# A change to a kernel

A Trainium2 kernel in Tile for eight cores. Each change is traced through the code before it is run; then its result is given, and at the end why.

## The inputs

From the reference program:

~~~python
D_MODEL = 2048
BATCH = 1
SEQ = 256
DEPTH = 1
GLA_HEADS = 4
GLA_KEY_DIM = D_MODEL // 2
GLA_VALUE_DIM = D_MODEL
GLA_HEAD_K = GLA_KEY_DIM // GLA_HEADS
GLA_HEAD_V = GLA_VALUE_DIM // GLA_HEADS
GK_RANK = 16
GATE_LOGIT_NORMALIZER = 16.0
CHUNK = 64
CONV_WIDTH = D_MODEL
CONV_K = 3
FFN_HIDDEN = ((8 * D_MODEL + 3 * 256 - 1) // (3 * 256)) * 256
EPS = 1e-6
IN_SPLITS = [
    GLA_KEY_DIM,
    GLA_KEY_DIM,
    GLA_VALUE_DIM,
    GLA_VALUE_DIM,
    GK_RANK,
    CONV_WIDTH,
    CONV_WIDTH,
    CONV_WIDTH,
    D_MODEL,
    D_MODEL,
]
IN_COLS = int(sum(IN_SPLITS))
SPLIT_IDX = [int(i) for i in np.cumsum(IN_SPLITS)[:-1]]
kernel_name = "hybrid_gla_shortconv_gated_merge"
_drawn_inputs = setup_float32
def setup_float32(seed: int = 0) -> dict:
    key = jax.random.key(0)
    ks = jax.random.split(key, 12)
    f32 = jnp.float32
    nrm = lambda k, shape, scale: jax.random.normal(k, shape, f32) * scale
    return {
        "x": nrm(ks[0], (BATCH, SEQ, D_MODEL), 1.0),
        "mix_norm_w": 1.0 + nrm(ks[1], (DEPTH, D_MODEL), 0.02),
        "w_in": nrm(ks[2], (DEPTH, D_MODEL, IN_COLS), D_MODEL ** -0.5),
        "w_gk_up": nrm(ks[3], (DEPTH, GK_RANK, GLA_KEY_DIM), GK_RANK ** -0.5),
        "b_gk_up": nrm(ks[4], (DEPTH, GLA_KEY_DIM), 0.1),
        "gla_norm_w": 1.0 + nrm(ks[5], (DEPTH, GLA_HEAD_V), 0.02),
        "conv_w": nrm(ks[6], (DEPTH, CONV_K, CONV_WIDTH), CONV_K ** -0.5),
        "w_out": nrm(ks[7], (DEPTH, D_MODEL, D_MODEL), D_MODEL ** -0.5),
        "ffn_norm_w": 1.0 + nrm(ks[8], (DEPTH, D_MODEL), 0.02),
        "w_gate_up": nrm(ks[9], (DEPTH, D_MODEL, 2 * FFN_HIDDEN), D_MODEL ** -0.5),
        "w_down": nrm(ks[10], (DEPTH, FFN_HIDDEN, D_MODEL), FFN_HIDDEN ** -0.5),
        "final_norm_w": 1.0 + nrm(ks[11], (D_MODEL,), 0.02),
    }
def setup_float32(seed=0):
    import zlib
    import numpy as np
    out = dict(_drawn_inputs(seed))
    spreads = {}
    factors = {'b_gk_up': 4.433, 'gla_norm_w': 8.0, 'ffn_norm_w': 4.424, 'final_norm_w': 2.909}
    for name, (base, spread) in spreads.items():
        noise = np.random.default_rng([zlib.crc32(name.encode()), seed]).standard_normal(out[name].shape)
        drawn = base * np.exp(spread * noise) if base else spread * noise
        out[name] = __import__('jax').numpy.asarray(drawn.astype(out[name].dtype))
    for name, factor in factors.items():
        out[name] = (out[name] * factor).astype(out[name].dtype)
    return out
def setup_inputs():
    return {k: jnp.asarray(v).astype(jnp.bfloat16) for k, v in setup_float32(0).items()}
~~~

## The kernel

This version passes the check below.

~~~python
import numpy as np
import concourse.bass as bass
from concourse import mybir
from concourse.libnrt import PhysicalAddress, get_dma_mask_from_physical, logical_to_physical_core_id
from concourse.masks import make_identity
BF = mybir.dt.bfloat16
F32 = mybir.dt.float32
AF = mybir.ActivationFunctionType
ALU = mybir.AluOpType
ET = mybir.EngineType
EPS = 1e-6
ALL8 = ("core_a", "core_b", "hbm")
def input_shard_spec():
    return {
        "b_gk_up": (None, ("core_a", "core_b")),
        "w_gk_up": (None, None, ("core_a", "core_b")),
        "conv_w": (None, None, ALL8),
        "ffn_norm_w": (None, ALL8),
        "gla_norm_w": (None, "hbm"),
        "final_norm_w": (ALL8,),
        "w_out": (None, None, ALL8),
        "w_down": (None, None, ALL8),
    }
def kernel(tc, ins, outs):
    nc = tc.nc
    out = outs[0]
    x, w_in, w_gu = ins["x"], ins["w_in"], ins["w_gate_up"]
    RG = [list(range(8))]
    mm, act, dve, pool_e, sp = nc.tensor.matmul, nc.scalar.activation, nc.vector, nc.gpsimd, nc.sync
    SYNC = mybir.DependencyInfo(mybir.DependencyClass.Sync, mybir.DependencyReason.DATA)
    sb_cm = tc.sbuf_pool(name="sb", bufs=1)
    ps_cm = tc.psum_pool(name="ps", bufs=1)
    with sb_cm as sb, ps_cm as ps:
        def T(shape, dt, name, tag=None):
            return sb.tile(shape, dt, name=name, tag=tag or name)
        def acc(shape, dt=F32, name="acc"):
            return ps.tile(shape, dt, name=name, tag="acc", bufs=5)
        def sm(shape, dt=F32, name="sm"):
            return ps.tile(shape, dt, name=name, tag="sm", bufs=3)
        scr = T([128, 2, 256], BF, "scr")
        ssr = T([128, 256], BF, "ssr")
        mr0 = T([128, 8, 2, 128], BF, "mr0")
        mr1 = [T([128, 8, 128], BF, f"mr1{b}") for b in range(2)]
        hr = T([128, 2, 2, 8, 128], BF, "hr")
        hsr = T([128, 256], BF, "hsr")
        ar = [T([128, 8, 256], BF, f"ar{c}") for c in range(6)]
        FW = (256, 192, 64)
        fr0 = T([128, 8, 136], F32, "fr0")
        fr1 = T([128, 8, 144], F32, "fr1")
        c1, c2 = 8 + FW[1] // 2, 8 + 128
        fr = [fr0[:, :, 0:129], fr1[:, :, 7:c1], fr1[:, :, c1:c2 + 1]]
        shared = [scr, ssr, mr0, *mr1, hr, hsr, *ar, fr0, fr1]
        NS = 16
        with tc.collective(replica_groups=RG, shared_outs=[s[0:64] if s is ar[5] else s[:] for s in shared], sems=NS) as cc, \
                tc.manual_schedule(engines={ET.PE, ET.Activation, ET.DVE, ET.SP, ET.Pool}):
            sems = list(cc.sems)
            def bcast(dst, src, pat):
                s = sems.pop(0)
                inc = cc.remote_dma_broadcast_einops(dst, src, remote_sem=s, repeat=pat)
                cc.wait_inc(s, inc, acquire=[dst])
            class Several:
                def __init__(self):
                    self.s, self.inc, self.dsts = sems.pop(0), 0, []
                def send(self, dst, src, pat):
                    self.inc += cc.remote_dma_broadcast_einops(dst, src, remote_sem=self.s, repeat=pat)
                    self.dsts.append(dst)
                def wait(self):
                    cc.wait_inc(self.s, self.inc, acquire=self.dsts)
            def sibling(dst, src):
                s = sems.pop(0)
                for arm in tc.SwitchCoreId([ET.Pool], n=256):
                    r = arm.logical % 8
                    to = logical_to_physical_core_id(arm.logical - r + (r ^ 1))
                    pa = PhysicalAddress.from_phys(to)
                    mask = get_dma_mask_from_physical(arm.pa.phys, to)
                    cc.remote_dma_fused([bass.RemoteDMATransfer(
                        dma_engine_mask=mask, srcs=[src], dsts=[bass.Dst(dst, rid=pa.rid, pnc=pa.pnc, write_sem=s.sem)])])
                cc.wait_inc(s, 16, acquire=[dst])
            warm = T([128, 256], BF, "warm")
            dve.memset(warm[:], 0.0)
            wps = acc([128, 256], F32, "wps")
            for i in range(12):
                mm(wps[:], lhsT=warm[:, 0:128], rhs=warm[:], start=True, stop=True)
            X = [T([128, 2048], BF, f"x{t}") for t in range(2)]
            xs = [[X[t][:, h * 1024:(h + 1) * 1024] for h in range(2)] for t in range(2)]
            crow = T([16, 128], BF, "crow")
            nc.scalar.dma_start(out=crow[:], in_=ins["mix_norm_w"][0, :].rearrange("(k p) -> k p", p=128))
            for h in range(2):
                for t in range(2):
                    (sp if h == 0 else nc.scalar).dma_start(out=xs[t][h], in_=x[0, t * 128:(t + 1) * 128, h * 1024:(h + 1) * 1024])
            nc.scalar.preload_act_table_set("natural_log_exp_and_others")
            pid = sp.partition_id()
            vpid = dve.partition_id()
            par = dve.snap(vpid % 2)
            opp = dve.snap(1 - vpid % 2)
            mycol = dve.snap(vpid * 256)
            qkcol = sp.snap((pid % 2) * 1024 + (pid // 2) * 256)
            chain = []
            def wload(dst, src, depth=3, paced=True):
                d = sp.dma_start(out=dst, in_=src)
                if paced:
                    if len(chain) >= depth:
                        tc.add_manual_dep(d.ins, chain[-depth], SYNC, reason="pace")
                    chain.append(d.ins.name)
                return d.ins
            held = {}
            def hold(key, ins_):
                held.setdefault(key, []).append(ins_)
            def release(key, after):
                for i_ in held.pop(key, []):
                    tc.add_manual_dep(i_, after.ins.name, SYNC, reason="hold")
            def kview(w, k0, k1, col):
                return w[0, k0 * 128:k1 * 128, col].rearrange("(k p) n -> p k n", p=128)
            def group(name, col0, n):
                tiles = []
                for i in range(2):
                    tl = T([128, 8, n], BF, f"{name}{i}")
                    wload(tl[:], kview(w_in, i * 8, (i + 1) * 8, bass.ds(pid * n + col0, n)))
                    tiles.append(tl)
                return lambda k, a=0, b=n: tiles[k // 8][:, k % 8, a:b]
            def group1(name, col0, n):
                tl = T([128, 16, n], BF, name)
                for i in range(2):
                    wload(tl[:, i * 8:i * 8 + 8, :], kview(w_in, i * 8, (i + 1) * 8, bass.ds(pid * n + col0, n)))
                return lambda k, a=0, b=n: tl[:, k, a:b]
            wqk = [T([128, 8, 256], BF, f"wqk{i}") for i in range(2)]
            for i in range(4):
                wload(wqk[i // 2][:, (i % 2) * 4:(i % 2) * 4 + 4, :], kview(w_in, i * 4, i * 4 + 4, bass.ds(qkcol, 256)), depth=6)
            def Wqk(k, a, b):
                return wqk[k // 8][:, k % 8, a:b]
            wv = [T([128, 8, 272], BF, f"wv{i}") for i in range(2)]
            for i in range(2):
                wload(wv[i][:, :, 256:272], kview(w_in, i * 8, i * 8 + 8, slice(6144, 6160)), paced=False)
                for j in range(2):
                    k0 = i * 8 + j * 4
                    wload(wv[i][:, j * 4:j * 4 + 4, 0:256], kview(w_in, k0, k0 + 4, bass.ds(pid * 256 + 2048, 256)), depth=6)
            pmf = T([128, 2], F32, "pmf")
            pm_np = np.zeros((8, 128, 2), np.float32)
            for r in range(8):
                for s in range(128):
                    if s % 16 < 2:
                        pm_np[r, s, 0] = float(r // 2 == s // 32)
                        pm_np[r, s, 1] = 1.0
            pm_d = nc.inline_tensor(pm_np)
            wload(pmf[:], pm_d[bass.ds(pid, 1), :, :].rearrange("a s n -> (a s) n"), paced=False)
            Wxc = group("wxc", 10256, 256)
            Wgc = group("wgc", 8208, 256)
            Wmb = group("wmb", 14352, 256)
            Wgb = group("wgb", 6160, 256)
            Wma = group1("wma", 12304, 256)
            Wg = group1("wg", 4096, 256)
            wo = [T([128, 8, 256], BF, f"wo{i}", tag=f"wv{i}") for i in range(2)]
            for i in range(2):
                wload(wo[i][:], kview(ins["w_out"], i * 8, i * 8 + 8, slice(0, 256)))
            gp0 = [T([128, 8, 384], BF, f"gp0{i}", tag=f"wxc{i}") for i in range(2)]
            up0 = [T([128, 8, 384], BF, f"up0{i}", tag=f"wgc{i}") for i in range(2)]
            for i in range(4):
                wload(gp0[i // 2][:, (i % 2) * 4:(i % 2) * 4 + 4, :],
                          kview(w_gu, i * 4, i * 4 + 4, bass.ds(pid * 704, 384)))
            for k0, k1, key in ((0, 2, None), (2, 4, "mg10"), (4, 6, "mg10"), (6, 8, "mg11"), (8, 12, "hr0"), (12, 16, "hr1")):
                d = wload(up0[k0 // 8][:, k0 % 8:k0 % 8 + k1 - k0, :],
                          kview(w_gu, k0, k1, bass.ds(pid * 704 + 5632, 384)), depth=4)
                if key:
                    hold(key, d)
            gu1 = [T([128, 8, 704], BF, f"gu1{i}", tag=["wma", "wg"][i]) for i in range(2)]
            for s_ in range(2):
                for i in range(2):
                    d = wload(gu1[i][:, :, s_ * 384:s_ * 384 + 320], kview(w_gu, i * 8, i * 8 + 8, bass.ds(pid * 704 + s_ * 5632 + 384, 320)))
                    if s_ == 0:
                        hold(["hr1", "hss"][i], d)
            wd = [T([128, 8 if c < 5 else 4, 256], BF, f"wd{c}", tag=["wqk0", "wqk1", "wmb0", "wmb1", "wgb0", "wgb1"][c]) for c in range(6)]
            wdv = ins["w_down"][0, :, :].rearrange("(r f) n -> f r n", r=8)
            for c in (0, 1, 5, 2, 3, 4):
                if c < 5:
                    wload(wd[c][:], wdv[c * 128:c * 128 + 128, :, :])
                else:
                    for b in range(2):
                        wload(wd[5][b * 64:b * 64 + 64, :, :], wdv[640:704, :, :].rearrange("f (a b) n -> b f a n", b=2)[b])
            fnw = ins["final_norm_w"]
            wfb = T([128, 256], BF, "wfb")
            wload(wfb[:], fnw[None, :].broadcast(0, 128) if hasattr(fnw[None, :], "broadcast") else fnw[None, :].to_broadcast([128, 256]))
            ident = T([128, 128], BF, "ident")
            make_identity(nc, ident[:])
            m01 = T([16, 1], F32, "m01")
            dve.tensor_scalar(m01[:], ident[0:16, 0:1], -1.0, None, op0=ALU.add)
            epsb = T([128, 1], F32, "epsb")
            pool_e.memset(epsb[:], EPS)
            crow2 = T([128, 128], BF, "crow2")
            wgk = T([128, 256], BF, "wgk")
            gkl = T([128, 2, 128], BF, "gkl")
            for z in (crow2, wgk, gkl):
                dve.memset(z[:], 0.0)
            ones = T([128, 128], BF, "ones")
            pool_e.memset(ones[:], 1.0)
            pool_e.dma_start(out=wgk[0:16, :], in_=ins["w_gk_up"][0, :, :])
            pool_e.dma_start(out=crow2[0:2, :], in_=ins["b_gk_up"][0, :].rearrange("(k p) -> k p", p=128))
            pool_e.dma_start(out=crow2[2:4, :], in_=ins["gla_norm_w"][0, :].rearrange("(k p) -> k p", p=128))
            pool_e.dma_start(out=crow2[4:10, :], in_=ins["conv_w"][0, :, :].rearrange("j (k p) -> (j k) p", p=128))
            pool_e.dma_start(out=crow2[10:12, :], in_=ins["ffn_norm_w"][0, :].rearrange("(k p) -> k p", p=128))
            zeros = T([128, 256], F32, "zeros")
            pool_e.memset(zeros[:], 0.0)
            cps = sm([128, 16], BF, "cps")
            nc.tensor.transpose(cps[:], crow[:, :], ident[0:16, 0:16])
            cw = T([128, 16], F32, "cw")
            dve.tensor_copy(cw[:], cps[:])
            pm = [T([128, 128], BF, f"pm{i}") for i in range(2)]
            xT = [T([128, 8, 256], BF, f"xT{h}") for h in range(2)]
            xTn = [T([128, 8, 256], BF, f"xTn{h}") for h in range(2)]
            ss = [[T([128, 1], F32, f"ss{t}{h}") for h in range(2)] for t in range(2)]
            junk = T([128, 1024], BF, "junk")
            junk2 = T([128, 1024], BF, "junk2")
            rs = [T([128, 1], F32, f"rs{t}") for t in range(2)]
            def rstd_of(dst, tmp, a, n):
                act(tmp, a, AF.Ln, scale=1.0 / n, bias=epsb[:])
                act(dst, tmp, AF.Exp, scale=-0.5)
            for h in range(2):
                tps = []
                for t in range(2):
                    tp = acc([128, 8, 128], BF, "tpx")
                    for k in range(8):
                        nc.tensor.transpose(tp[:, k, :], X[t][:, h * 1024 + k * 128:h * 1024 + (k + 1) * 128], ident[:])
                    tps.append(tp)
                for k in (0, 4):
                    for t in range(2):
                        if (t, h) != (0, 1) and (t, h, k) != (1, 0, 4):
                            dve.tensor_tensor(xT[h][:, k:k + 4, t * 128:(t + 1) * 128], tps[t][:, k:k + 4, :],
                                              cw[:, h * 8 + k:h * 8 + k + 4, None].to_broadcast([128, 4, 128]), op=ALU.mult)
                        else:
                            for j in range(k, k + 4):
                                act(xT[h][:, j, t * 128:(t + 1) * 128], tps[t][:, j, :], AF.Copy, scale=cw[:, h * 8 + j:h * 8 + j + 1])
            for h in range(2):
                act(junk[:], xs[0][h], AF.Square, accum_out=ss[0][h][:])
                dve.scalar_tensor_tensor(junk2[:], xs[1][h], 1.0, xs[1][h], op0=ALU.mult, op1=ALU.mult,
                                         accum_out=ss[1][h][:])
            dgh = [T([128, 128], BF, f"dgh{t}") for t in range(2)]
            dgl = [T([128, 128], BF, f"dgl{t}") for t in range(2)]
            rtmp = [T([128, 1], F32, f"rtmp{t}") for t in range(2)]
            for t in range(2):
                dve.tensor_tensor(rtmp[t][:], ss[t][0][:], ss[t][1][:], op=ALU.add)
            for t in range(2):
                act(rtmp[t][:], rtmp[t][:], AF.Ln, scale=1.0 / 2048, bias=epsb[:])
            for t in range(2):
                act(rs[t][:], rtmp[t][:], AF.Exp, scale=-0.5)
            for t in range(2):
                dve.tensor_scalar(dgh[t][:], ident[:], rs[t][:], None, op0=ALU.mult)
            for t in range(2):
                dve.scalar_tensor_tensor(dgl[t][:], ident[:], rs[t][:], dgh[t][:], op0=ALU.mult, op1=ALU.subtract)
            def xk(k, a=0, b=256):
                return xTn[k // 8][:, k % 8, a:b]
            def xr(k, a=0, b=256):
                return xT[k // 8][:, k % 8, a:b]
            def colmm(W, a, n=128, t0=0, t1=256, name="pc", xf=None, mid=None):
                p = acc([128, t1 - t0], F32, name)
                for k in range(16):
                    mm(p[:n, :], lhsT=W(k, a, a + n), rhs=(xf or xk)(k, t0, t1), start=(k == 0), stop=(k == 15))
                    if mid and k == 7:
                        mid()
                return p
            def halves(W, name, xf, mid={}):
                p = [acc([128, 256], F32, f"{name}{b}") for b in range(2)]
                n = 0
                for h, b in ((0, 0), (0, 1), (1, 0), (1, 1)):
                    for k in range(h * 8, h * 8 + 8):
                        mm(p[b][:], lhsT=W(k, b * 128, b * 128 + 128), rhs=xf(k), start=(k == 0), stop=(k == 15))
                        n += 1
                        if n in mid:
                            mid[n]()
                return p
            pqk = [acc([128, 256], F32, f"pqk{b}") for b in range(2)]
            for i in range(4):
                for b in range(2):
                    for k in range(i * 4, i * 4 + 4):
                        mm(pqk[b][:], lhsT=Wqk(k, b * 128, b * 128 + 128), rhs=xr(k), start=(k == 0), stop=(k == 15))
            def rms_rows():
                rbp = sm([128, 256], F32, "rbp")
                for t in range(2):
                    mm(rbp[:, t * 128:(t + 1) * 128], lhsT=ones[:], rhs=dgh[t][:], start=True, stop=False)
                    mm(rbp[:, t * 128:(t + 1) * 128], lhsT=ones[:], rhs=dgl[t][:], start=False, stop=True)
                rb = T([128, 256], F32, "rb")
                act(rb[:], rbp[:], AF.Copy)
                qk = T([128, 2, 256], BF, "qk")
                for b in range(2):
                    dve.tensor_tensor(qk[:, b, :], pqk[b][:], rb[:], op=ALU.mult)
                sibling(scr[:], qk[:])
                return rb, qk
            psv = [acc([128, 272], F32, f"psv{t}") for t in range(2)]
            for q_ in range(4):
                if q_ == 3:
                    rb, qk = rms_rows()
                for t in range(2):
                    for k in range(q_ * 4, q_ * 4 + 4):
                        mm(psv[t][:], lhsT=xr(k, t * 128, t * 128 + 128), rhs=wv[k // 8][:, k % 8, :], start=(k == 0), stop=(k == 15))
            pool_e.tensor_tensor(xTn[1][:], xT[1][:], rb[:, None, :].to_broadcast([128, 8, 256]), op=ALU.mult)
            vt = []
            for t in range(2):
                act(gkl[:, t, 0:16], psv[t][:, 256:272], AF.Copy, scale=rs[t][:])
            for t in range(2):
                v = T([128, 256], BF, f"v{t}")
                act(v[:], psv[t][:, 0:256], AF.Copy, scale=rs[t][:])
                vt.append(v)
            dve.tensor_tensor(xTn[0][:], xT[0][:], rb[:, None, :].to_broadcast([128, 8, 256]), op=ALU.mult)
            xo = T([128, 2, 256], BF, "xo")
            for t in range(2):
                dve.tensor_copy(xo[:, t, :], X[t][:, bass.ds(mycol, 256)])
            gkp = sm([128, 256], BF, "gkp")
            gklT = T([128, 256], BF, "gklT")
            cps2 = sm([128, 128], BF, "cps2")
            cw2 = T([128, 12], F32, "cw2")
            psgk = sm([128, 2, 256], F32, "psgk")
            def gk_t():
                for t in range(2):
                    nc.tensor.transpose(gkp[:, t * 128:(t + 1) * 128], gkl[:, t, :], ident[:])
                act(gklT[:], gkp[:], AF.Copy)
                nc.tensor.transpose(cps2[:], crow2[:, :], ident[:])
                act(cw2[:], cps2[:, 0:12], AF.Copy)
            def gk_mm():
                for d in range(2):
                    mm(psgk[:, d, :], lhsT=wgk[:, d * 128:(d + 1) * 128], rhs=gklT[:], start=True, stop=True)
            pxc = halves(Wxc, "pxc", xr, {8: gk_t, 16: gk_mm})
            xc = []
            za = [T([128, 256], F32, f"za{d}") for d in range(2)]
            zm = [T([128, 256], F32, f"zm{d}") for d in range(2)]
            B = [T([128, 256], F32, f"B{d}") for d in range(2)]
            E = T([128, 2, 2, 256], F32, "E")
            pM = T([128, 2], F32, "pM")
            gM = T([128, 2], F32, "gM")
            nb = T([128, 2, 2, 2], F32, "nb")
            for d in range(2):
                act(za[d][:], psgk[:, d, :], AF.Abs, bias=cw2[:, d:d + 1])
            for d in range(2):
                dve.tensor_scalar(zm[d][:], psgk[:, d, :], cw2[:, d:d + 1], 0.0, op0=ALU.add, op1=ALU.min)
            for d in range(2):
                act(za[d][:], za[d][:], AF.Exp, scale=-1.0)
                act(za[d][:], za[d][:], AF.Ln, bias=1.0)
            def mids(d):
                Bm = B[d][:].rearrange("p (c f) -> p c f", c=2)[:, :, 63]
                dve.tensor_scalar(nb[:, 0, d, :], Bm, -1.0 / 16, float(np.log(1.0 / 16)), op0=ALU.mult, op1=ALU.add)
                dve.tensor_scalar(nb[:, 1, d, :], Bm, 1.0 / 16, None, op0=ALU.mult)
                dve.tensor_tensor(pM[:, d:d + 1], B[d][:, 191:192], B[d][:, 63:64], op=ALU.subtract)
            for d in range(2):
                dve.tensor_tensor(zm[d][:], zm[d][:], za[d][:], op=ALU.subtract)
                if d == 1:
                    mids(0)
                dve.tensor_tensor_scan(B[d][:], zm[d][:], zeros[:], 0.0, op0=ALU.add, op1=ALU.add)
            mids(1)
            for d in range(2):
                for s_, sg_ in ((0, 1.0), (1, -1.0)):
                    for c in range(2):
                        act(E[:, s_, d, c * 128:c * 128 + 128], B[d][:, c * 128:c * 128 + 128], AF.Exp, scale=sg_ / 16,
                            bias=nb[:, s_, d, c:c + 1])
                act(gM[:, d:d + 1], pM[:, d:d + 1], AF.Exp, scale=1.0 / 16)
            for b in range(2):
                tt = T([128, 256], F32, f"xc{b}")
                dve.tensor_tensor(tt[:], pxc[b][:], rb[:], op=ALU.mult)
                xc.append(tt)
            u = []
            cv = []
            pgc = halves(Wgc, "pgc", xk)
            def conv(b):
                c1 = T([128, 256], F32, f"cv{b}")
                w0, w1, w2 = (cw2[:, 4 + 2 * j + b:5 + 2 * j + b] for j in range(3))
                dve.tensor_scalar(c1[:], u[b][:], w2, None, op0=ALU.mult)
                dve.scalar_tensor_tensor(c1[:, 1:], u[b][:, :255], w1, c1[:, 1:], op0=ALU.mult, op1=ALU.add)
                dve.scalar_tensor_tensor(c1[:, 2:], u[b][:, :254], w0, c1[:, 2:], op0=ALU.mult, op1=ALU.add)
                cv.append(c1)
            def u_mult():
                for b in range(2):
                    uu = T([128, 256], F32, f"u{b}")
                    dve.tensor_tensor(uu[:], pgc[b][:], xc[b][:], op=ALU.mult)
                    u.append(uu)
            qkd = T([128, 2, 2, 256], BF, "qkd")
            ke = T([128, 2, 128], BF, "ke")
            for i in range(2):
                pool_e.tensor_scalar(pm[i][:], ones[:], pmf[:, i:i + 1], None, op0=ALU.mult)
            for src, slot in ((qk, par), (scr, opp)):
                dve.tensor_tensor(qkd[:, bass.ds(slot, 1), :, :].rearrange("p a d f -> p (a d f)"),
                                  src[:].rearrange("p d f -> p (d f)"),
                                  E[:, bass.ds(slot, 1), :, :].rearrange("p a d f -> p (a d f)"), op=ALU.mult)
            qd, kd = qkd[:, 0], qkd[:, 1]
            for d in range(2):
                dve.tensor_scalar(ke[:, d, :], kd[:, d, 0:128], gM[:, d:d + 1], None, op0=ALU.mult)
            u_mult()
            tmb = []
            psc = sm([128, 384], F32, "psc")
            S = T([128, 384], BF, "S")
            S2 = T([128, 2, 128], BF, "S2")
            def scores():
                for j, (kt, ks, qs) in enumerate(((kd, 0, 0), (kd, 128, 128), (ke, 0, 128))):
                    for d in range(2):
                        mm(psc[:, j * 128:(j + 1) * 128], lhsT=kt[:, d, ks:ks + 128], rhs=qd[:, d, qs:qs + 128],
                           start=(d == 0), stop=(d == 1))
                dve.tensor_copy(S[:], psc[:])
                pool_e.affine_select(S2[:], S[:, 0:256].rearrange("p (a f) -> p a f", a=2), pattern=[[0, 2], [1, 128]],
                                     compare_op=ALU.is_ge, fill=0.0, base=0, channel_multiplier=-1)
                conv(0)
                conv(1)
            pmb = halves(Wmb, "pmb", xk, {16: scores})
            for b in range(2):
                tt = T([128, 256], F32, f"tmb{b}", tag=f"zm{b}")
                act(tt[:], pmb[b][:], AF.Copy)
                tmb.append(tt)
            pso = sm([128, 2, 256], F32, "pso")
            sqo = T([128, 2, 256], BF, "sqo", tag="qk")
            osb = T([128, 2, 256], F32, "osb", tag="junk")
            pss = sm([128, 256], F32, "pss")
            sss = T([16, 256], BF, "sss")
            def hi_lo(dst, p):
                hi = T([16, 256], BF, "hi")
                act(hi[:], p[0:16, :], AF.Copy)
                dve.scalar_tensor_tensor(dst[:], hi[:], m01[:], p[0:16, :], op0=ALU.mult, op1=ALU.add)
            def out_mm():
                for b in range(2):
                    bs = slice(b * 128, b * 128 + 128)
                    mm(pso[:, b, 0:128], lhsT=vt[0][:, bs], rhs=S2[:, 0, :], start=True, stop=True)
                    mm(pso[:, b, 128:256], lhsT=vt[0][:, bs], rhs=S[:, 256:384], start=True, stop=False)
                    mm(pso[:, b, 128:256], lhsT=vt[1][:, bs], rhs=S2[:, 1, :], start=False, stop=True)
                act(sqo[:], pso[:], AF.Square)
                act(osb[:], pso[:], AF.Copy)
            def sum_mm():
                for bb in range(2):
                    mm(pss[:], lhsT=ones[:], rhs=sqo[:, bb, :], start=(bb == 0), stop=(bb == 1))
                hi_lo(sss, pss)
                bcast(ssr[:], sss[:], "R p f -> S (R p) f")
            out_mm()
            pgb = halves(Wgb, "pgb", xk, {7: sum_mm})
            yb = []
            for b in range(2):
                y = T([128, 256], F32, f"yb{b}", tag=f"B{b}")
                dve.tensor_tensor(y[:], pgb[b][:], cv[b][:], op=ALU.mult)
                yb.append(y)
            ya = []
            def gla_norm():
                prs = sm([128, 256], F32, "prs")
                mm(prs[:], lhsT=pm[0][:], rhs=ssr[:], start=True, stop=True)
                ro = T([128, 256], F32, "ro", tag="rb")
                rstd_of(ro[:], ro[:], prs[:], 512)
                nc.scalar.preload_act_table_set("silu_and_others")
                for b in range(2):
                    y = T([128, 256], F32, f"ya{b}", tag=f"xc{b}")
                    dve.scalar_tensor_tensor(y[:], osb[:, b, :], cw2[:, 2 + b:3 + b], ro[:], op0=ALU.mult, op1=ALU.mult)
                    ya.append(y)
            pxo = sm([128, 2, 256], BF, "pxo")
            for t in range(2):
                for b in range(2):
                    nc.tensor.transpose(pxo[:, b, t * 128:(t + 1) * 128], xo[:, t, b * 128:(b + 1) * 128], ident[:])
            xoT = T([128, 2, 256], F32, "xoT", tag="junk2")
            dve.tensor_copy(xoT[:], pxo[:])
            xwT = [T([128, 256], F32, f"xwT{b}", tag=f"za{b}") for b in range(2)]
            wf5 = T([128, 2], F32, "wf5")
            dve.tensor_scalar(wf5[:], cw2[:, 10:12], 0.5, None, op0=ALU.mult)
            for b in range(2):
                dve.tensor_scalar(xwT[b][:], xoT[:, b, :], cw2[:, 10 + b:11 + b], None, op0=ALU.mult)
            mg0 = T([128, 2, 128], BF, "mg0")
            mg1 = [T([128, 128], BF, f"mg1{b}") for b in range(2)]
            def ma_act(b, t, p):
                ta = T([128, 128], F32, f"ta{b}{t}", tag=f"ta{b}")
                act(ta[:], p[:], AF.Tanh, scale=0.5)
                return ta
            def ma_ya(b, t, ta):
                dve.scalar_tensor_tensor(ta[:], ta[:], 1.0, ya[b][:, t * 128:t * 128 + 128], op0=ALU.add, op1=ALU.mult)
            def g_mm(b, t):
                p = colmm(Wg, b * 128, t0=t * 128, t1=t * 128 + 128, name="pg")
                sg = T([128, 128], F32, f"sg{b}{t}", tag=f"sg{b}")
                act(sg[:], p[:], AF.Silu)
                return sg
            def merge(b, t, ta, sg, dst):
                dve.tensor_tensor(ta[:], ta[:], sg[:], op=ALU.mult)
                return dve.tensor_tensor(dst, ta[:], yb[b][:, t * 128:t * 128 + 128], op=ALU.add)
            pma = [colmm(Wma, 0, t0=0, t1=128, name="pma", mid=gla_norm)]
            pma.append(colmm(Wma, 128, t0=0, t1=128, name="pma"))
            tas = [ma_act(b, 0, pma[b]) for b in range(2)]
            for b in range(2):
                act(tmb[b][:], tmb[b][:], AF.Tanh, scale=0.5)
            for b in range(2):
                ma_ya(b, 0, tas[b])
            for b in range(2):
                dve.scalar_tensor_tensor(yb[b][:], tmb[b][:], 1.0, yb[b][:], op0=ALU.add, op1=ALU.mult)
            for b in range(2):
                sg = g_mm(b, 0)
                merge(b, 0, tas[b], sg, mg0[:, b, :])
            bcast(mr0[:], mg0[:], "R p b f -> S p R b f")
            for b in range(2):
                ta = ma_act(b, 1, colmm(Wma, b * 128, t0=128, t1=256, name="pma"))
                ma_ya(b, 1, ta)
                sg = g_mm(b, 1)
                release(f"mg1{b}", merge(b, 1, ta, sg, mg1[b][:]))
                bcast(mr1[b][:], mg1[b][:], "R p f -> S p R f")
            nc.scalar.preload_act_table_set("natural_log_exp_and_others")
            hs = [T([128, 2, 128], BF, f"hs{t}") for t in range(2)]
            h1 = [T([128, 2, 128], F32, f"h1{t}", tag=["xT0", "xT1"][t]) for t in range(2)]
            ab = [T([128, 2, 128], BF, f"ab{t}") for t in range(2)]
            hsq = T([128, 2, 256], BF, "hsq")
            def wout_mm(p, t, db, bs, first, last):
                n = 0
                for b in bs:
                    for r in range(8):
                        rhs = mr0[:, r, b, :] if t == 0 else mr1[b][:, r, :]
                        mm(p[:], lhsT=wo[r // 4][:, (r * 2 + b) % 8, db * 128:db * 128 + 128], rhs=rhs,
                           start=(first and n == 0), stop=(last and n == 8 * len(bs) - 1))
                        n += 1
            hr1s = None
            def wout_evac(t, db, p):
                tsl = slice(t * 128, t * 128 + 128)
                d = dve.scalar_tensor_tensor(hs[t][:, db, :], p[:], wf5[:, db:db + 1], xwT[db][:, tsl], op0=ALU.mult, op1=ALU.add)
                a = act(ab[t][:, db, :], p[:], AF.Copy, scale=0.5)
                dve.scalar_tensor_tensor(h1[t][:, db, :], p[:], 0.5, xoT[:, db, tsl], op0=ALU.mult, op1=ALU.add)
                if t == 0:
                    bcast(hr[:, 0, db], hs[0][:, db, :], "R p f -> S p R f")
                else:
                    hr1s.send(hr[:, 1, db], hs[1][:, db, :], "R p f -> S p R f")
                if db == 1:
                    release(f"hr{t}", a if t == 0 else d)
            def wout_post(t):
                act(hsq[:, :, t * 128:t * 128 + 128], h1[t][:], AF.Square)
            ph = [acc([128, 128], F32, f"ph{b}") for b in range(2)]
            for db in range(2):
                wout_mm(ph[db], 0, db, (0, 1), True, True)
                wout_evac(0, db, ph[db])
            wout_post(0)
            hr1s = Several()
            ph1 = [acc([128, 128], F32, f"ph{b}") for b in range(2)]
            for db in range(2):
                wout_mm(ph1[db], 1, db, (0,), True, False)
            for db in range(2):
                wout_mm(ph1[db], 1, db, (1,), False, True)
                wout_evac(1, db, ph1[db])
            hr1s.wait()
            wout_post(1)
            hss = T([16, 256], BF, "hss")
            def hsum():
                p = sm([128, 256], F32, "phs")
                for b in range(2):
                    mm(p[:], lhsT=ones[:], rhs=hsq[:, b, :], start=(b == 0), stop=(b == 1))
                hi_lo(hss, p)
                bcast(hsr[:], hss[:], "R p f -> S (R p) f")
            h1n = [T([128, 256], F32, f"h1n{t}", tag=f"u{t}") for t in range(2)]
            rhx = T([128, 258], F32, "rhx")
            rt = [rhx[:, 256 + t:257 + t] for t in range(2)]
            def hnat(t):
                p = sm([128, 256], BF, "phn")
                for db in range(2):
                    nc.tensor.transpose(p[:, db * 128:(db + 1) * 128], ab[t][:, db, :], ident[:])
                return dve.tensor_tensor(h1n[t][:], p[:], xo[:, t, :], op=ALU.add)
            def hrstd():
                p = sm([128, 260], F32, "prh")
                mm(p[:, 0:256], lhsT=pm[1][:], rhs=hsr[:], start=True, stop=True)
                for t in range(2):
                    mm(p[:, 256 + t:257 + t], lhsT=hsr[:, t * 128:t * 128 + 128], rhs=pm[1][:, 0:1], start=True, stop=True)
                rstd_of(rhx[:], rhx[:], p[:, 0:258], 2048)
                nc.scalar.preload_act_table_set("silu_and_others")
            def gw(c, k):
                return gp0[k // 8][:, k % 8, c * 128:c * 128 + 128] if c < 3 else gu1[k // 8][:, k % 8, (c - 3) * 128:(c - 2) * 128]
            def uw(c, k):
                return up0[k // 8][:, k % 8, c * 128:c * 128 + 128] if c < 3 else gu1[k // 8][:, k % 8, 384 + (c - 3) * 128:384 + (c - 2) * 128]
            BK = [2 * r + b for b in range(2) for r in range(8)]
            def gu_mm(p, wf, sl, lo=0, hi=16, mid=None):
                for j in range(lo, hi):
                    k = BK[j]
                    if sl is None:
                        mm(p[:], lhsT=wf(k), rhs=hr[:, :, k % 2, k // 2, :], start=(j == 0), stop=(j == 15))
                    else:
                        mm(p[:, sl * 128:(sl + 1) * 128], lhsT=wf(k), rhs=hr[:, sl, k % 2, k // 2, :],
                           start=(j == 0), stop=(j == 15))
                    if mid and j == 7:
                        mid()
            aT = [T([128 if c < 5 else 64, 256], BF, f"aT{c}", tag=f"aT{c % 3}") for c in range(6)]
            ars = []
            def glu(c, pg, pu):
                n = 128 if c < 5 else 64
                gt = T([128, 256], F32, f"gt{c}", tag=["B0", "B1"][c % 2])
                dve.tensor_tensor(gt[:n, :], pg, rhx[:n, 0:256], op=ALU.mult)
                act(gt[:n, :], gt[:n, :], AF.Silu)
                dve.tensor_tensor(aT[c][:], gt[:n, :], pu, op=ALU.mult)
                if c in (0, 3, 4, 5):
                    ars.append(Several())
                ars[-1].send(ar[c][0:n], aT[c][:], "R p f -> S p R f")
                if c in (2, 3, 4, 5):
                    ars[-1].wait()
                if c == 5:
                    a5 = ar[5][:].rearrange("p (a b) f -> p b a f", b=2)
                    dve.tensor_copy(a5[64:128, 0], a5[0:64, 1])
            pgs = [acc([128, 256], F32, "pgg") for c in range(3)]
            for b in range(2):
                for c in range(3):
                    gu_mm(pgs[c], lambda k: gw(c, k), 0, b * 8, b * 8 + 8)
                    if (b, c) == (1, 0):
                        hsum()
                    if (b, c) == (1, 1):
                        release("hss", hnat(0))
                        hnat(1)
            for c in range(3):
                gu_mm(pgs[c], lambda k: gw(c, k), 1)
            for c in range(3):
                pu = acc([128, 256], F32, "puu")
                gu_mm(pu, lambda k: uw(c, k), None, mid=hrstd if c == 0 else None)
                glu(c, pgs[c][:], pu[:])
            for i in range(2):
                pool_e.tensor_copy(gu1[i][:, :, 320:384], gu1[i][:, :, 640:704])
            for c in range(3, 5):
                pg = acc([128, 256], F32, "pgg")
                pu = acc([128, 256], F32, "puu")
                gu_mm(pg, lambda k: gw(c, k), None)
                gu_mm(pu, lambda k: uw(c, k), None)
                glu(c, pg[:], pu[:])
            pm5 = acc([128, 256], F32, "pm5")
            gu_mm(pm5, lambda k: gu1[k // 8][:, k % 8, 256:384], None)
            glu(5, pm5[0:64, :], pm5[64:128, :])
            nc.scalar.preload_act_table_set("natural_log_exp_and_others")
            def down_mm(p, t, n0, n1, cs):
                for c in cs:
                    if c < 5:
                        for r in range(8):
                            mm(p[:], lhsT=ar[c][:, r, t * 128:(t + 1) * 128], rhs=wd[c][:, r, n0:n1],
                               start=(c == 0 and r == 0), stop=False)
                    else:
                        for a in range(4):
                            mm(p[:], lhsT=ar[5][:, 2 * a, t * 128:(t + 1) * 128], rhs=wd[5][:, a, n0:n1],
                               start=False, stop=(a == 3))
            def down_send(i, t, p, n0, n1):
                n = n1 - n0
                h2 = T([128, n], F32, f"h2{i}", tag=f"cv{i % 2}")
                fs = T([128, 8 + n // 2 + 1], F32, f"fs{i}")
                j3 = T([128, n], BF, f"j3{i}", tag=["S", "S2"][i % 2])
                dve.scalar_tensor_tensor(h2[:], p[:], rt[t], h1n[t][:, n0:n1], op0=ALU.mult, op1=ALU.add)
                sq, f0 = (7, 7) if i == 1 else (8 + n // 2, 8)
                act(j3[:], h2[:], AF.Square, accum_out=fs[:, sq:sq + 1])
                release(f"fr{i}", dve.tensor_tensor(fs[:, 8:8 + n // 2].bitcast(BF), h2[:], wfb[:, n0:n1], op=ALU.mult))
                bcast(fr[i], fs[:, f0:f0 + n // 2 + 1], "R p f -> S p R f")
            fsum = [T([128, 1], F32, f"fsum{t}") for t in range(3)]
            def rsum(i):
                src = fr0[:, :, 128] if i == 0 else fr1[:, :, 7] if i == 1 else fr1[:, :, c2]
                return dve.tensor_reduce(fsum[i][:], src, axis=mybir.AxisListType.X, op=ALU.add)
            def frv(t, r0, r1):
                return (fr1 if t else fr0)[:].bitcast(BF)[:, r0:r1, 16 * t:16 * t + 256]
            def rows(t, a, b):
                return out[0, t * 128:(t + 1) * 128, :].rearrange("p (r f) -> p r f", r=8)[:, :, a:b]
            n1 = FW[1]
            pd0 = acc([128, 256], F32, "pd0")
            pda = acc([128, n1], F32, "pda")
            pdb = acc([128, 256 - n1], F32, "pdb")
            down_mm(pd0, 0, 0, 256, range(5))
            down_mm(pda, 1, 0, n1, (0,))
            down_mm(pd0, 0, 0, 256, (5,))
            down_send(0, 0, pd0, 0, 256)
            down_mm(pda, 1, 0, n1, range(1, 6))
            ot0 = T([128, 8, 256], BF, "ot0", tag="wma")
            ot1 = T([128, 8, 256], BF, "ot1", tag="wg")
            def store(eng, t, ot, r0, r1):
                return eng.dma_start(out=out[0, t * 128:t * 128 + 128, r0 * 256:r1 * 256], in_=ot[:, r0:r1, :].rearrange("p r f -> p (r f)"))
            rsum(0)
            rf0 = T([128, 1], F32, "rf0")
            rstd_of(rf0[:], fsum[0][:], fsum[0][:], 2048)
            down_send(1, 1, pda, 0, n1)
            down_mm(pdb, 1, n1, 256, range(6))
            dve.tensor_scalar(ot0[:], frv(0, 0, 8), rf0[:], None, op0=ALU.mult)
            hold("fr2", store(sp, 0, ot0, 0, 8).ins)
            down_send(2, 1, pdb, n1, 256)
            rsum(1)
            bias1 = T([128, 1], F32, "bias1")
            dve.tensor_scalar(bias1[:], fsum[1][:], 1.0 / 2048, EPS, op0=ALU.mult, op1=ALU.add)
            rsum(2)
            rf1 = T([128, 1], F32, "rf1")
            act(rf1[:], fsum[2][:], AF.Ln, scale=1.0 / 2048, bias=bias1[:])
            act(rf1[:], rf1[:], AF.Exp, scale=-0.5)
            act(ot1[:, 6:8, :], frv(1, 6, 8), AF.Copy, scale=rf1[:])
            for r0, r1 in ((0, 2), (2, 6)):
                dve.tensor_scalar(ot1[:, r0:r1, :], frv(1, r0, r1), rf1[:], None, op0=ALU.mult)
                store(sp, 1, ot1, r0, r1)
            store(nc.scalar, 1, ot1, 6, 8)
~~~

## The check

Each version is built for the chip and then run in the instruction-level simulator with its race detector on. The run must end, and the outputs must be finite and agree with the reference within bounds. A version can fail by a data race, a semaphore race, a deadlock, NaN or inf, wrong values, a read of memory that it has not written, or a refusal by the build. The simulator fills memory that was never written with NaN and refuses most reads of bytes that still belong to an earlier tile. Tile gives a tile its slot at its first write; tiles of one tag take their slots in the order in which the code first writes them, while other ready work may be reordered; a deadlock over slots is found when the kernel is built. The race detector takes semaphore waits and drains, with what follows from them, as order. Queue order serves between TensorE's matmuls and transposes, except in the row-tile case below; on another engine it does not order a compute instruction's write after an earlier compute instruction's read, whatever the distance. It also counts as data races, when nothing orders them, two engines on one PSUM bank and 32-partition quadrant, reads included; two matmuls from different row tiles of one tiling mode into one bank and quadrant; and two Pool instructions in which different Q7 cores both read or both write the same 16 partitions, the cores being counted from each operand's start partition. A wait on an engine's compute instruction covers its earlier compute instructions. Most reads of SBUF or PSUM bytes last written under another tensor's name are refused, padding included.

## Change 1, to the kernel above

~~~diff
--- before.py
+++ after.py
@@ -38,6 +38,7 @@
         def sm(shape, dt=F32, name="sm"):
             return ps.tile(shape, dt, name=name, tag="sm", bufs=3)
         scr = T([128, 2, 256], BF, "scr")
+        gkr = T([128, 256], BF, "gkr")
         ssr = T([128, 256], BF, "ssr")
         mr0 = T([128, 8, 2, 128], BF, "mr0")
         mr1 = [T([128, 8, 128], BF, f"mr1{b}") for b in range(2)]
@@ -49,8 +50,8 @@
         fr1 = T([128, 8, 144], F32, "fr1")
         c1, c2 = 8 + FW[1] // 2, 8 + 128
         fr = [fr0[:, :, 0:129], fr1[:, :, 7:c1], fr1[:, :, c1:c2 + 1]]
-        shared = [scr, ssr, mr0, *mr1, hr, hsr, *ar, fr0, fr1]
-        NS = 16
+        shared = [scr, gkr, ssr, mr0, *mr1, hr, hsr, *ar, fr0, fr1]
+        NS = 17
         with tc.collective(replica_groups=RG, shared_outs=[s[0:64] if s is ar[5] else s[:] for s in shared], sems=NS) as cc, \
                 tc.manual_schedule(engines={ET.PE, ET.Activation, ET.DVE, ET.SP, ET.Pool}):
             sems = list(cc.sems)
@@ -94,6 +95,7 @@
             par = dve.snap(vpid % 2)
             opp = dve.snap(1 - vpid % 2)
             mycol = dve.snap(vpid * 256)
+            mykk = dve.snap(vpid * 2)
             qkcol = sp.snap((pid % 2) * 1024 + (pid // 2) * 256)
             chain = []
             def wload(dst, src, depth=3, paced=True):
@@ -128,12 +130,13 @@
                 wload(wqk[i // 2][:, (i % 2) * 4:(i % 2) * 4 + 4, :], kview(w_in, i * 4, i * 4 + 4, bass.ds(qkcol, 256)), depth=6)
             def Wqk(k, a, b):
                 return wqk[k // 8][:, k % 8, a:b]
-            wv = [T([128, 8, 272], BF, f"wv{i}") for i in range(2)]
-            for i in range(2):
-                wload(wv[i][:, :, 256:272], kview(w_in, i * 8, i * 8 + 8, slice(6144, 6160)), paced=False)
-                for j in range(2):
-                    k0 = i * 8 + j * 4
-                    wload(wv[i][:, j * 4:j * 4 + 4, 0:256], kview(w_in, k0, k0 + 4, bass.ds(pid * 256 + 2048, 256)), depth=6)
+            gwo = T([128, 2, 128], BF, "gwo")
+            dve.memset(gwo[:], 0.0)
+            wload(gwo[:, :, 0:16], w_in[0, bass.ds(pid * 256, 256), 6144:6160].rearrange("(k p) n -> p k n", p=128), paced=False)
+            wv = [T([128, 8, 256], BF, f"wv{i}") for i in range(2)]
+            for i in range(4):
+                wload(wv[i // 2][:, (i % 2) * 4:(i % 2) * 4 + 4, :],
+                      kview(w_in, i * 4, i * 4 + 4, bass.ds(pid * 256 + 2048, 256)), depth=6)
             pmf = T([128, 2], F32, "pmf")
             pm_np = np.zeros((8, 128, 2), np.float32)
             for r in range(8):
@@ -187,16 +190,15 @@
             pool_e.memset(epsb[:], EPS)
             crow2 = T([128, 128], BF, "crow2")
             wgk = T([128, 256], BF, "wgk")
-            gkl = T([128, 2, 128], BF, "gkl")
-            for z in (crow2, wgk, gkl):
-                dve.memset(z[:], 0.0)
+            dve.memset(crow2[:], 0.0)
             ones = T([128, 128], BF, "ones")
             pool_e.memset(ones[:], 1.0)
-            pool_e.dma_start(out=wgk[0:16, :], in_=ins["w_gk_up"][0, :, :])
             pool_e.dma_start(out=crow2[0:2, :], in_=ins["b_gk_up"][0, :].rearrange("(k p) -> k p", p=128))
             pool_e.dma_start(out=crow2[2:4, :], in_=ins["gla_norm_w"][0, :].rearrange("(k p) -> k p", p=128))
             pool_e.dma_start(out=crow2[4:10, :], in_=ins["conv_w"][0, :, :].rearrange("j (k p) -> (j k) p", p=128))
             pool_e.dma_start(out=crow2[10:12, :], in_=ins["ffn_norm_w"][0, :].rearrange("(k p) -> k p", p=128))
+            for r in range(8):
+                pool_e.dma_start(out=wgk[r * 16:r * 16 + 16, :], in_=ins["w_gk_up"][0, :, :])
             zeros = T([128, 256], F32, "zeros")
             pool_e.memset(zeros[:], 0.0)
             cps = sm([128, 16], BF, "cps")
@@ -204,7 +206,8 @@
             cw = T([128, 16], F32, "cw")
             dve.tensor_copy(cw[:], cps[:])
             pm = [T([128, 128], BF, f"pm{i}") for i in range(2)]
-            xT = [T([128, 8, 256], BF, f"xT{h}") for h in range(2)]
+            xTa = T([128, 16, 256], BF, "xT")
+            xT = [xTa[:, h * 8:h * 8 + 8, :] for h in range(2)]
             xTn = [T([128, 8, 256], BF, f"xTn{h}") for h in range(2)]
             ss = [[T([128, 1], F32, f"ss{t}{h}") for h in range(2)] for t in range(2)]
             junk = T([128, 1024], BF, "junk")
@@ -228,6 +231,8 @@
                         else:
                             for j in range(k, k + 4):
                                 act(xT[h][:, j, t * 128:(t + 1) * 128], tps[t][:, j, :], AF.Copy, scale=cw[:, h * 8 + j:h * 8 + j + 1])
+            xown = T([128, 2, 256], BF, "xown")
+            dve.tensor_copy(xown[:], xTa[:, bass.ds(mykk, 2), :])
             for h in range(2):
                 act(junk[:], xs[0][h], AF.Square, accum_out=ss[0][h][:])
                 dve.scalar_tensor_tensor(junk2[:], xs[1][h], 1.0, xs[1][h], op0=ALU.mult, op1=ALU.mult,
@@ -271,6 +276,12 @@
                 for b in range(2):
                     for k in range(i * 4, i * 4 + 4):
                         mm(pqk[b][:], lhsT=Wqk(k, b * 128, b * 128 + 128), rhs=xr(k), start=(k == 0), stop=(k == 15))
+            pgk = sm([128, 256], F32, "pgk")
+            for k in range(2):
+                mm(pgk[:], lhsT=gwo[:, k, :], rhs=xown[:, k, :], start=(k == 0), stop=(k == 1))
+            gkp = T([16, 256], BF, "gkp")
+            act(gkp[:], pgk[0:16, :], AF.Copy)
+            bcast(gkr[:], gkp[:], "R p f -> S (R p) f")
             def rms_rows():
                 rbp = sm([128, 256], F32, "rbp")
                 for t in range(2):
@@ -283,40 +294,35 @@
                     dve.tensor_tensor(qk[:, b, :], pqk[b][:], rb[:], op=ALU.mult)
                 sibling(scr[:], qk[:])
                 return rb, qk
-            psv = [acc([128, 272], F32, f"psv{t}") for t in range(2)]
+            psv = [acc([128, 256], F32, f"psv{t}") for t in range(2)]
             for q_ in range(4):
                 if q_ == 3:
                     rb, qk = rms_rows()
                 for t in range(2):
                     for k in range(q_ * 4, q_ * 4 + 4):
                         mm(psv[t][:], lhsT=xr(k, t * 128, t * 128 + 128), rhs=wv[k // 8][:, k % 8, :], start=(k == 0), stop=(k == 15))
-            pool_e.tensor_tensor(xTn[1][:], xT[1][:], rb[:, None, :].to_broadcast([128, 8, 256]), op=ALU.mult)
+            gkn = T([128, 256], BF, "gkn")
+            dve.tensor_tensor(gkn[:], gkr[:], rb[:], op=ALU.mult)
+            pool_e.tensor_tensor(xTn[1][:], xT[1], rb[:, None, :].to_broadcast([128, 8, 256]), op=ALU.mult)
             vt = []
             for t in range(2):
-                act(gkl[:, t, 0:16], psv[t][:, 256:272], AF.Copy, scale=rs[t][:])
-            for t in range(2):
                 v = T([128, 256], BF, f"v{t}")
-                act(v[:], psv[t][:, 0:256], AF.Copy, scale=rs[t][:])
+                act(v[:], psv[t][:], AF.Copy, scale=rs[t][:])
                 vt.append(v)
-            dve.tensor_tensor(xTn[0][:], xT[0][:], rb[:, None, :].to_broadcast([128, 8, 256]), op=ALU.mult)
+            dve.tensor_tensor(xTn[0][:], xT[0], rb[:, None, :].to_broadcast([128, 8, 256]), op=ALU.mult)
             xo = T([128, 2, 256], BF, "xo")
             for t in range(2):
                 dve.tensor_copy(xo[:, t, :], X[t][:, bass.ds(mycol, 256)])
-            gkp = sm([128, 256], BF, "gkp")
-            gklT = T([128, 256], BF, "gklT")
             cps2 = sm([128, 128], BF, "cps2")
             cw2 = T([128, 12], F32, "cw2")
             psgk = sm([128, 2, 256], F32, "psgk")
             def gk_t():
-                for t in range(2):
-                    nc.tensor.transpose(gkp[:, t * 128:(t + 1) * 128], gkl[:, t, :], ident[:])
-                act(gklT[:], gkp[:], AF.Copy)
                 nc.tensor.transpose(cps2[:], crow2[:, :], ident[:])
                 act(cw2[:], cps2[:, 0:12], AF.Copy)
             def gk_mm():
                 for d in range(2):
-                    mm(psgk[:, d, :], lhsT=wgk[:, d * 128:(d + 1) * 128], rhs=gklT[:], start=True, stop=True)
-            pxc = halves(Wxc, "pxc", xr, {8: gk_t, 16: gk_mm})
+                    mm(psgk[:, d, :], lhsT=wgk[:, d * 128:(d + 1) * 128], rhs=gkn[:], start=True, stop=True)
+            pxc = halves(Wxc, "pxc", xr, {4: gk_t, 8: gk_mm})
             xc = []
             za = [T([128, 256], F32, f"za{d}") for d in range(2)]
             zm = [T([128, 256], F32, f"zm{d}") for d in range(2)]
@@ -487,7 +493,8 @@
                 bcast(mr1[b][:], mg1[b][:], "R p f -> S p R f")
             nc.scalar.preload_act_table_set("natural_log_exp_and_others")
             hs = [T([128, 2, 128], BF, f"hs{t}") for t in range(2)]
-            h1 = [T([128, 2, 128], F32, f"h1{t}", tag=["xT0", "xT1"][t]) for t in range(2)]
+            h1a = T([128, 2, 2, 128], F32, "h1", tag="xT")
+            h1 = [h1a[:, t] for t in range(2)]
             ab = [T([128, 2, 128], BF, f"ab{t}") for t in range(2)]
             hsq = T([128, 2, 256], BF, "hsq")
             def wout_mm(p, t, db, bs, first, last):
@@ -511,7 +518,7 @@
                 if db == 1:
                     release(f"hr{t}", a if t == 0 else d)
             def wout_post(t):
-                act(hsq[:, :, t * 128:t * 128 + 128], h1[t][:], AF.Square)
+                act(hsq[:, :, t * 128:t * 128 + 128], h1[t], AF.Square)
             ph = [acc([128, 128], F32, f"ph{b}") for b in range(2)]
             for db in range(2):
                 wout_mm(ph[db], 0, db, (0, 1), True, True)
~~~

### Trace

1. The hunks in order:
 - New shared tile `gkr` [128,256] BF, added to `shared`; `NS` 16 to 17.
 - `mykk = vpid * 2` on DVE.
 - `wv` narrows from 272 to 256 columns. New `gwo` [128,2,128] is memset, then loaded in columns 0:16.
 - The `wgk` and `gkl` memsets go; eight Pool DMAs fill `wgk`.
 - `xT0`/`xT1` become one tile `xTa` (tag `xT`) with two views.
 - New `xown` [128,2,256], copied at a dynamic index.
 - New PSUM `pgk` (tag `sm`), SBUF `gkp` [16,256], and a broadcast into `gkr`.
 - `psv` narrows; `gkn` = `gkr` × `rb`; the `gkl` transposes and `gklT` go; `gk_t`/`gk_mm` move to 4 and 8.
 - `h1` becomes one tile under tag `xT`.

2. Semaphores. `sems.pop(0)` calls after the change: gkr 1, sibling 1, ssr 1, mr0 1, mr1 2, hr t=0 2, hr1s 1, hsr 1, ars 4 (c = 0, 3, 4, 5), fr 3. The sum is 17, equal to `NS = 17`. Each semaphore has one stream and one wait, so no other increment can meet gkr's wait. The Trainium skill gives 256 hardware semaphores per core, and one more is a small growth.

3. Does `gwo` hold the right rows under its own name? `w_in[0, bass.ds(pid * 256, 256), 6144:6160]` on core 0 is rows 0..255, on core 3 768..1023, on core 7 1792..2047. As `(k p) n -> p k n` this gives k = 0,1 with 16 columns. The splits 1024+1024+2048+2048 give 6144, the gate's low-rank columns. The memset writes all 256 elements per partition before the load overwrites 0:16 of each k. That is a WAW pair between DVE and an SP DMA, which Tile orders by semaphore. The memset waits on nothing later, so SP is only briefly held. The load makes 256 runs of 32 bytes, far below the descriptor limit.

4. Does `xown` match those rows? `mykk` is 0, 6, 14 on cores 0, 3, 7, and `ds(mykk, 2)` reaches chunks 14..15 at most, inside 16. Chunk k of `xTa` holds rows k*128.., so chunks 2·pid and 2·pid+1 are rows pid*256..+255, as in `gwo`. The copy stands after both `h` trips, so every DVE and ScalarE writer of `xTa` precedes it in code. A dynamic read depends on the tile's possible range, and DVE's own earlier writes are also covered by Tile's waits. The register is a DVE snap, used on DVE. This closes.

5. `pgk`: two matmuls, k = 0 with start and k = 1 with stop, stationary [128,128], moving [128,256], 1 KiB of a bank. Rows 16..127 get zeros from the memset. ScalarE reads `pgk[0:16, :]` after the stop and writes all of `gkp` [16,256].
 The `sm` rotation of three: cps 0, pgk 1, rbp 2, cps2 0, psgk 1, psc 2. Before it was cps 0, rbp 1, gkp 2, cps2 0, psgk 1, psc 2, so later occupants keep their places. cps2 needs `cw`'s copy, and psgk needs the `gkp` copy; both come earlier. No slot cycle appears.

6. Can the broadcast hang? Sending needs `gkp`, which needs `pgk`, `xown` and `gwo`: all local, none behind the sibling exchange. Even if the wait held the Pool queue ahead of `sibling`, every core's send happens without the sibling data. DVE reaches `gkn` after the `qk` products and waits there; nothing that feeds `gkr` on any core lies later on DVE, ScalarE or PE. `gk_mm` at count 8 makes PE wait for `gkn`, and `pgk` was issued long before. No cycle is found.

7. Is `gkr` fully written and unraced? The pattern `"R p f -> S (R p) f"` puts core R's 16 rows at R*16..R*16+15: core 0 at 0, core 3 at 48, core 7 at 112. All 128 rows arrive, the shape pair of `sss`/`ssr`. Nothing else writes `gkr`, and its only reader, `gkn`, follows `wait_inc(..., acquire=[dst])`.

8. `wgk`: the eight DMAs write rows 0:16, 16:32, ..., 112:128, each the [16,256] shard. With the memset gone, every byte is still written, and the destinations are disjoint. In `gk_mm`, the contraction over 128 rows adds R = 0..7 of partial[R,p]·w[p], the whole projection. `rb` scales per token along the free axis, so `gkn` is normalised as `gkl` was by `rs`. Partials are rounded to bf16, then rounded again after `rb`; the earlier path rounded once. The result is divided by 16 in the exponent, so the added error stays of bf16 size.

9. `psv` and `wv`: [128,256] on both sides; `psv[t][:]` is 1 KiB in one bank. The `wo` tiles on `wv0`/`wv1` are 8*256*2 = 4096 bytes, equal to the new slot. Four paced loads remain, as before, so the pacing counts do not shift.

10. Does merging `xT` create a conflict with `h1`? `h1a` needs 2048 bytes of an 8192-byte slot. Its first write is in `wout_evac(0, 0, ...)`, after the last `xT` readers: `xown`, the `xTn` products and `pxc`. `h1[t]` is a view [128,2,128]; t=0 and t=1 are separate bytes and `wout_post` reads only its own half. Each half is written for db 0 and 1 before its Square. The view suits `act` without `[:]`.

11. Leftover names: `gkl`, `gklT` and the PSUM `gkp` have no remaining users. `xT[1]` and `xT[0]` are sliced views and legal operands. The Pool product starts at partition 0, so its Q7 cores keep their partitions. `gkn` has two SBUF inputs, both starting at partition 0, so the quadrant hang the Trainium skill describes does not arise.

12. Space in bytes: gkr +512, gwo +512, wv −512, gkl −512, gklT −512, gkp +512, gkn +512, xown +1024, net +1536. Adding the printed tiles by tag gives about 203,800 before and 205,300 after, against about 212,992 usable. Some 7 KiB remain.

13. Nothing traced leads to a failure. The riskiest new access is DVE's read of `gkr`, filled by eight cores; it is closed by `cc.wait_inc(s, inc, acquire=[dst])` with a private seventeenth semaphore. The remaining doubt is the dynamic row load and the added bf16 rounding. The forecast is a pass.

Verdict before the run: it passes the check (chance of passing: 84 in 100).

### Result

The version passed the check.

## Why change 1 passed

A near version read memory that it had not written, or went out of bounds:

~~~text
concourse.bass_interp.WorkerFailure: Worker process crashed during simulation: 1 (exit code 1), 2 (exit code 1), 4 (exit code 1), 5 (exit code 1), 6 (exit code 1), 7 (exit code 1), 8 (exit code 1)
Worker 1 raised ValueError: wgk_238: access pattern [[4096, 8], [1, 4096]] at element offset 0, with 2-byte elements, spans bytes [0, 8192) of each partition, counted from the tensor's first byte there, but the tensor's bytes there are [0, 512). On trn2 a run past the end does not wrap into the next partition: it lands on whatever is allocated after the tensor in the same one. Keep the access inside the tensor, or allocate one tensor that covers the whole range
[cut]
~~~

From that version to this one:

~~~diff
--- before.py
+++ after.py
@@ -194,9 +194,10 @@
             ones = T([128, 128], BF, "ones")
             pool_e.memset(ones[:], 1.0)
-            pool_e.dma_start(out=wgk[:].rearrange("(r k) n -> r k n", r=8), in_=ins["w_gk_up"][:, :, :].to_broadcast([8, 16, 256]))
             pool_e.dma_start(out=crow2[0:2, :], in_=ins["b_gk_up"][0, :].rearrange("(k p) -> k p", p=128))
             pool_e.dma_start(out=crow2[2:4, :], in_=ins["gla_norm_w"][0, :].rearrange("(k p) -> k p", p=128))
             pool_e.dma_start(out=crow2[4:10, :], in_=ins["conv_w"][0, :, :].rearrange("j (k p) -> (j k) p", p=128))
             pool_e.dma_start(out=crow2[10:12, :], in_=ins["ffn_norm_w"][0, :].rearrange("(k p) -> k p", p=128))
+            for r in range(8):
+                pool_e.dma_start(out=wgk[r * 16:r * 16 + 16, :], in_=ins["w_gk_up"][0, :, :])
             zeros = T([128, 256], F32, "zeros")
             pool_e.memset(zeros[:], 0.0)
~~~

The change most easily breaks where `wgk` is filled. The memset of `wgk` is gone and `gk_mm`, which already contracted over all 128 partitions of `wgk`, now needs weights in rows 16 to 127 where zeros stood before, so each 16-row block must hold a copy of the [16,256] shard. The passing lines are `for r in range(8):` with `out=wgk[r * 16:r * 16 + 16, :]`: each destination takes its 16 partitions from dim 0, and r = 0..7 covers rows 0 to 127 once.

The near version used one DMA with `wgk[:].rearrange("(r k) n -> r k n", r=8)`. That makes r the leading dim, stepping 16 rows of 256 elements, and pushes k into the run: the message's pattern `[[4096, 8], [1, 4096]]`. It spans bytes [0, 8192) per partition, while the tensor has [0, 512). The rule is in the message and in the Trainium skill's DMA page: the partition comes from dim 0 only, and a run past the row's end stays in that partition.

The other risk, `gkr`, is closed by `cc.wait_inc(s, inc, acquire=[dst])`. That call only declares the count; this core's later read of `gkr` for `gkn` waits for it. Eight senders fill rows R*16 to R*16+15.

On a chip. No chip run of this version is shown, and a pass in the simulator leaves that open.

The trace in hindsight. The forecast was right. Step 8 decided it: eight disjoint 16-row destinations replace the memset. It did not test how the destination maps to partitions, which is where the near version failed.

Step 5's rotation of `sm` holds: recounted, both orders put cps2 fourth, psgk fifth and psc sixth, so the later occupants keep their places. Step 2's 17 and step 10's 2048 of 8192 bytes also hold. 

Step 6 left open whether the wait holds the Pool queue; by default it executes nothing. Step 12's totals are unitemised, but its net +1536 recounts. The pass settles the doubts about the dynamic row load and the bf16 rounding, in the simulator only.

To carry over. When one SBUF tile is filled with several partition blocks by DMA, check that each destination pattern reaches its partitions through dim 0 alone, and that the blocks cover every row that a removed memset used to write.
